# A change to a kernel

A Trainium2 kernel in raw Bass. Each change is traced through the code before it is run; then its result is given, and at the end why.

## The inputs

From the reference program:

~~~python
D_MODEL = 1024
BATCH = 1
SEQ = 256
DEPTH = 1
SSD_EXPAND = 2
D_INNER = SSD_EXPAND * D_MODEL
SSD_HEAD_DIM = 64
SSD_HEADS = D_INNER // SSD_HEAD_DIM
SSD_GROUPS = 8
SSD_STATE = 128
SSD_CONV = 5
SSD_CHUNK = 128
CONV_DIM = D_INNER + 2 * SSD_GROUPS * SSD_STATE
ATTN_HEAD_DIM = 64
ATTN_Q_HEADS = D_MODEL // ATTN_HEAD_DIM
ATTN_KV_HEADS = 4
ATTN_WIDTH = ATTN_Q_HEADS * ATTN_HEAD_DIM
KV_WIDTH = ATTN_KV_HEADS * ATTN_HEAD_DIM
WINDOW = 128
BLOCK = 128
N_BUCKETS = 32
MAX_DISTANCE = 128
D_FF = 4 * D_MODEL
EPS = 1e-6
IN_SPLITS = (D_INNER, CONV_DIM, 2 * SSD_HEADS, ATTN_WIDTH, KV_WIDTH, KV_WIDTH, 2 * D_MODEL)
N_IN = sum(IN_SPLITS)
GRID_W = 64
N_HEADS = 8
HEAD_DIM = 64
ATTN_WIDTH_2 = N_HEADS * HEAD_DIM
CONV_WIDTH = D_MODEL // 2
CONV_K = 3
WIN_ROWS_MAX = 8
WIN_COLS = 16
Q_COL_BLOCK = 16
KEY_COL_SPAN = 32
D_FF_2 = 4 * D_MODEL
NEG_INF = -1e30
PROJ_SPLITS = [ATTN_WIDTH_2, ATTN_WIDTH_2, ATTN_WIDTH_2, CONV_WIDTH, CONV_WIDTH, CONV_WIDTH, D_MODEL]
def setup_inputs(seed=0):
    out = dict(first_inputs(seed))
    for name, value in second_inputs(seed + 1).items():
        if name != "x":
            out[name + "_2"] = value
    return out
def setup_inputs(seed=0):
    import zlib
    import numpy as np
    out = dict(_drawn_inputs(seed))
    spreads = {}
    factors = {'attn_sink': 8.0,
     'norm1_g_2': 4.884,
     'q_norm_g_2': 64.0,
     'k_norm_g_2': 64.0,
     'norm2_g_2': 35.408,
     'rpb_2': 8.0}
    for name, (base, spread) in spreads.items():
        noise = np.random.default_rng([zlib.crc32(name.encode()), seed]).standard_normal(out[name].shape)
        drawn = base * np.exp(spread * noise) if base else spread * noise
        out[name] = __import__('jax').numpy.asarray(drawn.astype(out[name].dtype))
    for name, factor in factors.items():
        out[name] = (out[name] * factor).astype(out[name].dtype)
    return out
~~~

## The kernel

This version passes the check below. Parts that the changes do not touch are left out, as marked.

~~~python
import math
from contextlib import ExitStack
import concourse.bass as bass
from concourse import mybir
F32 = mybir.dt.float32
F32R = mybir.dt.float32r
I32 = mybir.dt.int32
ALU = mybir.AluOpType
ACT = mybir.ActivationFunctionType
AX_X = mybir.AxisListType.X
P = 128
TOK = 256
RT = TOK // P
D = 1024
# ... lines 15 to 21 left out
CONV_TAPS = 5
XBC = 4096
XBC_CHUNKS = XBC // 512
PAD = 2
XROW = TOK + 2 * PAD
# ... lines 27 to 69 left out
PARAMS = [
    ("ident", P), ("gain", 32), ("flip", P), ("tri", 4 * P), ("ssd_gain", 16), ("conv_w", 5 * 32), ("conv_b", 32),
# ... lines 72 to 74 left out
PARAM_AT = {}
for _name, _width in PARAMS:
    PARAM_AT[_name] = (sum(w for n, w in PARAMS[:len(PARAM_AT)]), _width)
PARAM_COLS = sum(w for _, w in PARAMS)
# ... lines 79 to 84 stand in the diff
SQUARES_AT = {30: (0,), 32: (1,), 33: (2, 3), 34: (4,), 35: (5,), 36: (6,), 37: (7,)}
STRETCHES = [
    ("q", S_Q, "feat", 2), ("kv", S_KV, "kv", 3), ("q", S_Q1, "feat", 2), ("xbc", S_XBC, "feat", 2),
    ("z", S_Z0, "tok", 2), ("xbc", S_XBC1, "feat", 14), ("z", S_Z, "tok", 6), ("gate", S_GATE, "tok", 8), ("ao", S_AO, "acc", 4), ("so", S_SO, "acc", 8),
# ... lines 89 to 100 left out
        before = sum(row[0] == name for row in table)
# ... lines 102 to 110 left out
def build(nc, w_stream, w_kv, x_in, params_in, table_in, onehot_in, gate_bias_in, post_in, rpb_in,
          rel_scratch, out):
    slots = slot_table()
    ctx = ExitStack()
    with ctx:
# ... lines 116 to 134 left out
        conv_w = param("conv_w").rearrange("p (t k) -> p t k", t=CONV_TAPS)
        conv_b = param("conv_b")
# ... lines 137 to 170 left out
        conv_in = [at(f"conv_in{i}", [P, 4, XROW], 141376 + 8256 * i) for i in range(2)]
        conv_acc = [at(f"conv_acc{i}", [P, 4, TOK], home) for i, home in enumerate((145536, 153792, 133120, 137216))]
        def acc_of(c):
            return conv_acc[c if c < 4 else c % 2]
        xtok_half = [at(f"xtok{i}", [P, RT, D], home) for i, home in enumerate((159584, 184160))]
        zg_half = [at(f"zg{i}", [P, RT, D], home) for i, home in enumerate((167776, 175968))]
        def xtok(rows, first, count):
            return xtok_half[first // D][:, rows, first % D:first % D + count]
        def zg(rows, first, count):
            return zg_half[first // D][:, rows, first % D:first % D + count]
# ... lines 181 to 238 left out
        ps = ctx.enter_context(nc.psum_tensor("ps", [P, 8, 512], F32))
        def sem(name):
            return ctx.enter_context(nc.semaphore(name))
        landed = [sem(f"piece_landed{i}") for i in range(RAW_RING)]
        hi_ready, lo_ready, piece_done = sem("hi_ready"), sem("lo_ready"), sem("piece_done")
        half_landed, half_lo = sem("half_landed"), sem("half_lo")
        quarter_hi = [sem(f"quarter_hi{i}") for i in range(2)]
        warm_ready = sem("warm_ready")
        filled = [sem(f"bank_filled{b}") for b in range(8)]
        drained = [sem(f"bank_drained{b}") for b in range(8)]
        act_chain, dve_chain = sem("act_chain"), sem("dve_chain")
        x_landed = [sem(f"x_landed{r}") for r in range(RT)]
        first_params_landed, params_landed, rel_landed = (
            sem("first_params_landed"), sem("params_landed"), sem("rel_landed"))
        row_one, rel_saved, bias1_landed = sem("row_one"), sem("rel_saved"), sem("bias1_landed")
        pads_zero, a_ready = sem("pads_zero"), sem("a_ready")
        ssq_ready, meansq_ready, root_ready = sem("ssq_ready"), sem("meansq_ready"), sem("root_ready")
        hn_ready, turned_hi, x_ready = sem("hn_ready"), sem("turned_hi"), sem("x_ready")
        dt_neg, dt_exp, adt_ready, state_scaled = sem("dt_neg"), sem("dt_exp"), sem("adt_ready"), sem("state_scaled")
        negmax_ready, exp_ready, prob_ready, ot_hi_ready = (
            sem("negmax_ready"), sem("exp_ready"), sem("prob_ready"), sem("ot_hi_ready"))
# ... lines 260 to 265 stand in the diff
        ndt_ready = sem("ndt_ready")
        decay_scaled, own_ready, x_state_ready = sem("decay_scaled"), sem("own_ready"), sem("x_state_ready")
        pool_chain = sem("pool_chain")
        adt_wide_ready, cum_hi_ready, tables_ready, cum_s_ready = (
            sem("adt_wide_ready"), sem("cum_hi_ready"), sem("tables_ready"), sem("cum_s_ready"))
        gated, gsq_ready, gmean_ready, groot_ready, y_normed = (
            sem("gated"), sem("gsq_ready"), sem("gmean_ready"), sem("groot_ready"), sem("y_normed"))
        gate_bias_landed, gate_bias_second, gate_bias_rest, gate_ready = (
            sem("gate_bias_landed"), sem("gate_bias_second"), sem("gate_bias_rest"), sem("gate_ready"))
        mixed_ready, post_landed = sem("mixed_ready"), sem("post_landed")
        lows_out, square_ready, ff_hi_ready, ff_ready = (
            sem("lows_out"), sem("square_ready"), sem("ff_hi_ready"), sem("ff_ready"))
        bias2_landed, bias2_masked = sem("bias2_landed"), sem("bias2_masked")
        hsum_ready, hmean_ready, hroot_ready, qk_normed = (
            sem("hsum_ready"), sem("hmean_ready"), sem("hroot_ready"), sem("qk_normed"))
        tap2_ready, conv2_ready, co_hi_ready, co_ready = (
            sem("tap2_ready"), sem("conv2_ready"), sem("co_hi_ready"), sem("co_ready"))
# ... lines 283 to 288 stand in the diff
            eng.wait_ge(drained[where[key][0]], where[key][1] + 1)
        def drain_of(key):
            return drained[where[key][0]], 1
        def bank(key):
# ... lines 293 to 295 left out
        def _(pe):
# ... lines 297 to 319 left out
            joined_later = ("q", "cb2", "cc2", "ch2")
            pair = [0]
            def stream_hi_first(s):
                name, form, chunk, part, opens, closes = slots[s]
                hi, lo = w_hi[s % SPLIT_RING], w_lo[s % SPLIT_RING]
                turned_first, key = hi_first[name]
                if form == "wide":
                    seen = set()
                    for kt, i in ((0, 0), (0, 1), (0, 2), (1, 0), (1, 1), (1, 2), (0, 3), (1, 3),
                                  (2, 0), (2, 1), (2, 2), (2, 3), (3, 0), (3, 1), (3, 2), (3, 3)):
                        k = 4 * part + kt
                        if kt not in seen:
                            seen.add(kt)
# ... lines 333 to 384 left out
            def stream_crossed(s, between=None):
                name, part = slots[s][0], slots[s][3]
                a_hi, a_lo = gathered[name]
                pe.wait_ge(lo_ready, s + 2)
                for r in range(RT):
                    for n in range(2):
                        b = 2 * n + r
                        for t in range(2):
                            hi, lo = split_home(s + t)
                            if between and (r, n, t) == (1, 1, 1):
                                between()
# ... lines 396 to 406 left out
            def stream_rows(s, bank0, norm, first_turned):
                name = slots[s][0]
# ... lines 409 to 471 left out
            def stream_wide(s, bank_of, together, between=None):
                name, form, chunk, part, opens, closes = slots[s]
                hi, lo = w_hi[s % SPLIT_RING], w_lo[s % SPLIT_RING]
                def cols(kt, i):
                    return slice(kt * 512 + i * P, kt * 512 + i * P + P)
                def highs(i):
                    if opens:
                        claim((name, chunk, i), bank_of(i))
                    for kt in range(4):
                        pe.matmul(ps[:, bank_of(i), :], hi[:, cols(kt, i)], ht[:, :, 4 * part + kt, :],
                                  start=opens and kt == 0, stop=False, skip_group_check=True)
                def lows(i):
                    for kt in range(4):
                        ins = pe.matmul(ps[:, bank_of(i), 0:TOK], lo[:, cols(kt, i)],
                                        ht_hi[:, 4 * part + kt, :], start=False, stop=closes and kt == 3,
                                        skip_group_check=True)
                    return ins
                for first in range(0, 4, together):
                    for i in range(first, first + together):
                        highs(i)
                    if first == 0:
                        pe.wait_ge(lo_ready, s + 1)
                    for i in range(first, first + together):
                        ins = lows(i)
                        if closes and i < 3:
                            ins.then_inc(*fill_of((name, chunk, i)))
                    if first == 0 and together == 2 and between:
                        between(s)
                ins.then_inc(piece_done, 1)
                if closes:
                    where[(name, chunk, 3)][2] = (piece_done, s + 1)
            def stream_kv(s):
                part, opens, closes = slots[s][3:]
# ... lines 505 to 529 left out
                    where[("kv", 0, 2)][2] = (piece_done, s + 1)
            def stream(s, between=None):
                name, form, chunk, part, opens, closes = slots[s]
                hi, lo = w_hi[s % SPLIT_RING], w_lo[s % SPLIT_RING]
                pe.wait_ge(hi_ready, s + 1)
# ... lines 535 to 542 stand in the diff
                pe.wait_ge(lo_ready, s + 1)
                if name in hi_first and chunk == 0 and form != "acc":
                    stream_hi_first(s)
                    return
# ... lines 547 to 585 left out
                for half in range(2):
# ... lines 587 to 609 left out
                    if half == 0 and between:
                        between(s)
# ... lines 612 to 813 left out
            for s in range(SLOTS):
# ... lines 815 to 874 left out
                if s == S_Q2 + 2:
# ... lines 876 to 879 left out
                    ins.then_inc(*fill_of("scale"))
# ... lines 881 to 925 left out
        def _(act):
# ... lines 927 to 931 left out
            def split_hi(s):
# ... lines 933 to 939 left out
                act.activation(split_home(s)[0][:, 0:width(s)], raw[s % RAW_RING][:, 0:width(s)],
                               ACT.Copy).then_inc(hi_ready, 1)
# ... lines 942 to 954 left out
            def turned_hi_gain(name, j, dest, column):
                ready(act, (name, j))
                for i in range(2):
                    ins = act.activation(dest[:, 2 * j + i, :],
                                         ps[:, bank((name, j)), i * TOK:i * TOK + TOK],
                                         ACT.Copy, scale=column(2 * j + i))
                ins.then_inc(turned_hi, 1)
            def mix_hi(j):
                for q in range(4):
                    ready(act, (f"mix{j}", q))
                    act.activation(ht_hi[:, 2 * q:2 * q + 2, :],
                                   ps[:, bank((f"mix{j}", q)), :].rearrange("p (a b) -> p a b", a=2),
                                   ACT.Copy).then_inc(turned_hi, 1)
            def post_squares(name, r, squared, count, between=None):
                for n in range(2):
                    if n and between:
                        between()
# ... lines 972 to 982 left out
                act.activation(root[:, row], ssq[:, 2 + r:3 + r], ACT.Sqrt, bias=rstd[:, row],
                               scale=1.0 / D).then_inc(root_ready, 1)
            def norm_rows_hi(j, r):
                for k in range(2):
                    ready(act, (f"norm{j}", r, k))
                    for i in range(4):
                        f = 4 * k + i
                        ins = act.activation(ht_hi[:, f, r * P:r * P + P],
                                             ps[:, bank((f"norm{j}", r, k)), i * P:i * P + P],
                                             ACT.Copy, scale=gain[:, j, f:f + 1])
                    ins.then_inc(turned_hi, 1)
            def first_copies():
                for r in range(RT):
                    ready(act, ("mi", 0, r))
                    act.activation(ff_tmp[r][:, :], ps[:, r, :], ACT.Copy).then_inc(lows_out, 1)
            def first_hi():
                for r in range(RT):
                    ready(act, ("ff0", r))
                    act.activation(ff_hi[:, 0:4, r * P:r * P + P], ps[:, 2 + r, :].rearrange("p (f t) -> p f t", f=4),
                                   ACT.Copy).then_inc(ff_hi_ready, 1)
            def exps(a, logit, first, sink):
                act.wait_ge(negmax_ready, first + a + 1)
                k = a % 2
                for h in range(4):
                    ins = act.activation(logit[k][:, h, :], logit[k][:, h, :], ACT.Exp,
                                         bias=soft[:, k, 1, h:h + 1], accum_out=soft[:, k, 3, h:h + 1])
# ... lines 1009 to 1011 left out
            def decay_exps(g, c):
# ... lines 1013 to 1016 left out
                act.activation(decay[g % 2][c][:, :, :], ps[:, 5, :].rearrange("p (h l) -> p h l", h=PER_GROUP),
                               ACT.Exp).then_inc(*drain_of(key))
            def values_hi(a):
                r, tile = a // 4, 2 * (a % 4)
                ready(act, ("a1o", a))
                act.activation(ot_hi[:, tile:tile + 2, r * P:r * P + P],
                               ps[:, 7, 0:2 * P].rearrange("p (h i) -> p h i", h=2),
                               ACT.Copy).then_inc(ot_hi_ready, 1)
            def conv_active(c):
# ... lines 1026 to 1028 left out
                dest = acc_of(c)[:, :, :] if c < 4 else bc[:, 4 * (c - 4):4 * (c - 4) + 4, :]
                act.activation(dest, acc_of(c)[:, :, :], ACT.Silu).then_inc(conv_silu, 1)
            def prob_out(name, a, half, prob_t):
                key = (name + "p", a, half)
                ready(act, key)
                act.activation(prob_t[a % 2][:, :, 2 * half:2 * half + 2, :],
                               ps[:, 6 + half, :].rearrange("p (j h i) -> p j h i", j=2, h=2),
                               ACT.Copy).then_inc(*drain_of(key))
            def feed_forward(name, c):
                first = 8 * (name == "mi2") + c
                for half in range(2):
                    b = 4 * (c % 2) + 2 * half
                    ready(act, (name, c, 2 * half)), ready(act, (name, c, 2 * half + 1))
                    if c > 1 or name == "mi2":
                        act.wait_ge(ff_ready, 2 * first - 3 + half)
                    act.activation(ff_sum[half][:, :, :], ps[:, b:b + 2, TOK:2 * TOK],
                                   ACT.Copy).then_inc(lows_out, 1)
                for half in range(2):
# ... lines 1047 to 1052 stand in the diff
                           accum_out=ssq[:, 0:1]).then_inc(ssq_ready, 1)
            act.wait_ge(meansq_ready, 2)
            act.wait_ge(ssq_ready, 1)
            act.activation(root[:, 0:1], ssq[:, 0:1], ACT.Sqrt, bias=rstd[:, 0:1], scale=1.0 / D).then_inc(root_ready, 1)
# ... lines 1057 to 1059 left out
            act.activation(root[:, 1:2], ssq[:, 1:2], ACT.Sqrt, bias=rstd[:, 1:2], scale=1.0 / D).then_inc(root_ready, 1)
            act.wait_ge(first_params_landed, 16)
            for j in range(4):
                turned_hi_gain("norm0", j, ht_hi, lambda f: gain[:, 0, f:f + 1])
                if j == 0:
                    act.wait_ge(half_landed, 16)
                    act.activation(w_hi[0][:, 512:1024], raw[0][:, 512:1024], ACT.Copy).then_inc(quarter_hi[1], 1)
                    act.wait_ge(landed[0], 16)
                    act.activation(w_hi[0][:, 1024:], raw[0][:, 1024:], ACT.Copy).then_inc(hi_ready, 1)
            split_hi(1)
            for s in range(SLOTS):
                if 0 <= s - 28 < GROUPS:
# ... lines 1072 to 1076 left out
                    act.activation(cb[:, :, :], ps[:, 7, 0:2 * P].rearrange("p (c l) -> p c l", c=2),
                                   ACT.Copy).then_inc(*drain_of(key))
# ... lines 1079 to 1084 left out
                if 0 <= s - 28 < GROUPS - 1:
                    g = s - 27
                    if g == 1:
                        act.wait_ge(cum_s_ready, 1)
                    else:
# ... lines 1090 to 1095 stand in the diff
                    act.activation(rel_row[:, :], ps[0:Q_HEADS, 4, :], ACT.Copy).then_inc(*drain_of("rel"))
                if s == 1:
                    act.wait_ge(params_landed, 16)
                    act.activation(a_pos[:, :], param("a_log"), ACT.Exp).then_inc(a_ready, 1)
                if name == "q" and closes and chunk:
                    for half in range(2):
                        ready(act, ("q", 1, 2 * half)), ready(act, ("q", 1, 2 * half + 1))
                        b, f = WIDE_Q[2 * half], 4 + 2 * half
                        act.activation(q_t[:, f:f + 2, ::-1], ps[:, b:b + 2, TOK:2 * TOK],
                                       ACT.Copy, scale=HD ** -0.5).then_inc(later_lows, 1)
                elif name == "q" and closes:
                    for half in range(2):
                        ready(act, ("q", chunk, half))
                        f = 4 * chunk + 2 * half
                        act.activation(q_t[:, f:f + 2, ::-1],
                                       ps[:, bank(("q", chunk, half)), :].rearrange("p (a b) -> p a b", a=2),
                                       ACT.Copy, scale=HD ** -0.5).then_inc(*drain_of(("q", chunk, half)))
                if name == "kv" and closes:
                    ready(act, ("kv", 0, 0))
                    act.activation(k_t[:, :, :], ps[:, bank(("kv", 0, 0)), :].rearrange("p (a b) -> p a b", a=2),
                                   ACT.Copy).then_inc(*drain_of(("kv", 0, 0)))
                if s == S_KV + 3:
                    act.wait_ge(dt_neg, 1)
                    act.activation(dtw[:, 2], dtw[:, 1], ACT.Exp).then_inc(dt_exp, 1)
                    for r in range(RT):
                        act.activation(v_tok[:, r, :], ps[:, 6 + r, 0:256], ACT.Copy).then_inc(*drain_of(("kv", 0, 1 + r)))
                if 0 <= s - 10 < 8:
                    values_hi(s - 10)
                if s in TURN_AT:
                    c = TURN_AT[s]
                    if c == 0:
                        act.wait_ge(ndt_ready, 1)
                    for r in range(RT):
# ... lines 1129 to 1131 left out
                        act.activation(dest, ps[:, bank(("turn", c, r)), :],
                                       ACT.Copy).then_inc(*drain_of(("turn", c, r)))
                for c in SILU_AT.get(s, ()):
                    conv_active(c)
                if s == 9:
                    ready(act, "sums")
                    act.activation(sums[:, :, :], ps[:, 7, 0:4 * HEADS].rearrange("p (a b) -> p a b", a=4),
                                   ACT.Exp).then_inc(*drain_of("sums"))
                if 0 <= s - 8 < 8:
                    exps(s - 8, logit1, 0, True)
                if name == "xbc" and closes:
                    c = chunk
                    k = c % 2
                    if c == 0:
                        act.wait_ge(pads_zero, 1)
                    if c >= 2:
# ... lines 1148 to 1165 stand in the diff
                if s == 16:
                    conv_active(0), conv_active(1)
                    emptied(act, ("z", 0, 0)), emptied(act, ("z", 0, 1))
                    act.activation(zg(all_rows, 0, 512), zg(all_rows, 0, 512), ACT.Silu).then_inc(z_first_silu, 1)
                if s == 18:
                    ready(act, "cum")
                    act.activation(cum_hi[:, :, :], ps[:, 6, :].rearrange("p (u l) -> p u l", u=4),
                                   ACT.Copy).then_inc(cum_hi_ready, 1)
                if 0 <= s - 29 < GROUPS:
                    key = ("state", s - 29)
                    ready(act, key)
                    act.activation(state[:, :, :], ps[:, 7, :].rearrange("p (a b) -> p a b", a=2),
                                   ACT.Copy).then_inc(*drain_of(key))
                if 0 <= s - 28 < GROUPS:
                    decay_exps(s - 28, 1)
                if 0 <= s - 28 < GROUPS:
# ... lines 1182 to 1185 left out
                    for c in range(RT):
                        for h in range(PER_GROUP):
                            ins = act.activation(skipped[g % 2][:, c, h * HD:h * HD + HD],
                                                 xtok(c, g * GW + h * HD, HD), ACT.Copy,
                                                 scale=own_skip[:, c, 4 * g + h:4 * g + h + 1])
                    ins.then_inc(skip_ready, 1)
                if s == 31:
                    for c in (2, 3):
                        emptied(act, ("z", c, 0)), emptied(act, ("z", c, 1))
                    act.activation(zg_half[1][:, :, :], zg_half[1][:, :, :], ACT.Silu).then_inc(z_last_silu, 1)
# ... lines 1196 to 1203 left out
                if s == 26:
                    act.wait_ge(cum_ready, 1)
                    for c in range(RT):
                        for j in range(PER_GROUP):
                            ins = act.activation(cum_l[c][:, :, j, :], cum[:, 2 * c:2 * c + 2, :], ACT.Identity,
                                                 scale=quad[:, 2 + j:3 + j], bias=quad[:, 6 + j:7 + j])
                    ins.then_inc(tables_ready, 1)
                if name == "z" and closes:
                    for r in range(RT):
                        key = ("z", chunk, r)
                        ready(act, key)
                        act.activation(zg(r, chunk * 512, 512), ps[:, bank(key), :],
                                       ACT.Silu if chunk == 1 else ACT.Copy).then_inc(*drain_of(key))
# ... lines 1217 to 1256 left out
                if name in ("q2", "k2") and closes:
# ... lines 1258 to 1260 left out
                    for r in range(RT):
                        key = (name, 0, r)
                        scale = row_scale[:, 0, r:r + 1]
                        ready(act, key)
                        link(act.activation(qk2[:, r, part_of * 512:part_of * 512 + 512],
                                            ps[:, bank(key), :], ACT.Copy, scale=scale))
                        if part_of or r:
                            act.wait_ge(hsum_ready, 2 * part_of + r)
                        act.activation(ff_tmp[0][:, :], ps[:, bank(key), :],
                                       ACT.Square, scale=scale).then_inc(*drain_of(key))
# ... lines 1271 to 1273 left out
                if name == "v2" and closes:
                    for r in range(RT):
                        ready(act, ("v2", 0, r))
                        act.activation(v2[:, r, :], ps[:, bank(("v2", 0, r)), :],
                                       ACT.Copy, scale=row_scale[:, 0, r:r + 1]).then_inc(*drain_of(("v2", 0, r)))
                if s == 93:
                    for j in range(4):
                        key = ("qk", j)
                        ready(act, key)
                        act.activation(qk2_t[:, 2 * j:2 * j + 2, ::-1 if j < 2 else 1],
                                       ps[:, bank(key), :].rearrange("p (a b) -> p a b", a=2),
                                       ACT.Copy, scale=qk_gain[:, j // 2:j // 2 + 1]).then_inc(*drain_of(key))
                if 0 <= s - 95 < 4:
                    exps(s - 95, logit2, 8, False)
                if 0 <= s - 97 < 4:
# ... lines 1289 to 1291 left out
                    act.activation(o2_hi[:, 2 * g:2 * g + 2, r * P:r * P + P],
                                   ps[:, 7, 0:2 * P].rearrange("p (h i) -> p h i", h=2),
                                   ACT.Copy).then_inc(ot_hi_ready, 1)
                if name in ("cb2", "cc2", "ch2") and closes:
                    dest = {"cb2": cb2, "cc2": cc2, "ch2": ch2}[name]
                    for i in range(4):
                        ready(act, (name, 0, i))
                        act.activation(dest[:, i, :, :], ps[:, i, :].rearrange("p (h t) -> p h t", h=2),
                                       ACT.Copy).then_inc(*drain_of((name, 0, i)))
# ... lines 1301 to 1303 left out
                if s == S_CH2 + 2:
                    act.wait_ge(gated2, 1)
                    for i in range(4):
                        act.activation(acc2[:, i, :], z2[:, i, 1:1 + TOK], ACT.Copy,
                                       scale=conv_w2[:, 1, i:i + 1]).then_inc(tap2_ready, 1)
                if s == S_CH2 + 4:
                    act.wait_ge(conv2_ready, 1)
                    act.activation(co_hi[:, :, :], acc2[:, :, :], ACT.Copy).then_inc(co_hi_ready, 1)
                if name == "g2" and closes:
                    for r in range(RT):
# ... lines 1314 to 1318 left out
                        act.activation(gates2[:, r, chunk * 512:chunk * 512 + 512], ps[:, bank(key), :],
                                       ACT.Sigmoid, scale=row_scale[:, 0, r:r + 1]).then_inc(*drain_of(key))
# ... lines 1321 to 1331 left out
        def _(dve):
# ... lines 1333 to 1374 left out
            def turned_lo_gain(name, j, hi, lo, column):
# ... lines 1376 to 1382 left out
                ins.then_inc(*drain_of((name, j)))
            def mix_lo(j):
                for q in range(4):
# ... lines 1386 to 1388 left out
                    dve.tensor_tensor(ht_lo[:, 2 * q:2 * q + 2, :],
                                      ps[:, bank(key), :].rearrange("p (a b) -> p a b", a=2),
                                      ht_hi[:, 2 * q:2 * q + 2, :].bitcast(F32),
                                      ALU.subtract).then_inc(*drain_of(key))
            def post_norm(name, which, r, between=None):
                row = slice(r, r + 1)
                half_first = name == "wo" and r == 1
                def scaled_by_gain(n):
                    cols = slice(n * 512, n * 512 + 512)
                    dve.tensor_tensor(hn[:, r, cols], ps[:, 2 * n + r, :], g_post[:, which, cols],
                                      ALU.mult).then_inc(*drain_of((name, n, r)))
# ... lines 1400 to 1417 left out
                for n in range(2):
# ... lines 1419 to 1421 left out
                    for at0 in (n * 512, n * 512 + 256):
                        cols = slice(at0, at0 + 256)
                        dve.scalar_tensor_tensor(x[:, r, cols], hn[:, r, cols], rstd[:, row],
                                                 x[:, r, cols], ALU.mult, ALU.add).then_inc(x_ready, 1)
# ... lines 1426 to 1481 left out
            def softmax_max(name, a, logit, bias):
# ... lines 1483 to 1485 left out
                for half in range(2):
                    key = (name + "s", a, half)
                    ready(dve, key)
                    dve.scalar_tensor_tensor(logit[k][:, 2 * half:2 * half + 2, :],
                                             ps[:, 4 + half, :].rearrange("p (h j) -> p h j", h=2),
                                             HD ** -0.5, bias(half), ALU.mult,
                                             ALU.add).then_inc(*drain_of(key))
# ... lines 1493 to 1495 left out
            def values_lo(a):
                r, tiles = a // 4, slice(2 * (a % 4), 2 * (a % 4) + 2)
                dve.wait_ge(ot_hi_ready, a + 1)
                dve.tensor_tensor(ot_lo[:, tiles, r * P:r * P + P],
                                  ps[:, 7, 0:2 * P].rearrange("p (h i) -> p h i", h=2),
                                  ot_hi[:, tiles, r * P:r * P + P].bitcast(F32),
                                  ALU.subtract).then_inc(*drain_of(("a1o", a)))
# ... lines 1503 to 1551 left out
            def minus_log():
                f, z, p = dtw[:, 1], dtw[:, 3], dtw[:, 5]
                link(dve.scalar_tensor_tensor(p, p, 1.0, z, ALU.add, ALU.mult))
                dve.scalar_tensor_tensor(ndt[:, :, :], p, -2.0, f, ALU.mult, ALU.add).then_inc(ndt_ready, 1)
            def conv_taps(c, tiles):
                k = c % 2
                done = {}
                for n, tap in enumerate((0, 1, 3, 4)):
                    for i in tiles:
                        f = 4 * c + i
                        if n == 0:
                            dve.wait_ge(conv_tap0, 4 * c + i + 1)
# ... lines 1564 to 1576 left out
            def ssd_choose(g, c):
                ready(dve, ("decay", g, c, 0)), ready(dve, ("decay", g, c, 1))
                both = [ps[:, 5 + d, :].rearrange("p (h l) -> p h l", h=PER_GROUP) for d in range(2)]
                dve.copy_predicated(both[0], tri[:, 2].bitcast(I32).unsqueeze(1).to_broadcast([P, PER_GROUP, P]),
                                    both[1]).then_inc(*drain_of(("decay", g, c, 1)))
# ... lines 1582 to 1609 left out
            def own_terms(g):
# ... lines 1611 to 1614 left out
                for c in range(RT):
                    ins = dve.scalar_tensor_tensor(own_skip[:, c, heads], dt[:, c, HEADS + 4 * g:HEADS + 4 * g + 4],
                                                   own_cb[:, g, c:c + 1], param("d_skip")[:, heads],
                                                   ALU.mult, ALU.add)
                ins.then_inc(own_ready, 1)
            def ssd_gate(g):
# ... lines 1621 to 1627 left out
                ins.then_inc(*drain_of(("off", g)))
                dve.wait_ge(x_state_ready, 2 * (g + 1))
                dve.wait_ge(skip_ready, g + 1)
                dve.tensor_tensor(own, ps[:, 4, :].rearrange("p (c f) -> p c f", c=2), skipped[g % 2][:, :, :], ALU.add).then_inc(*drain_of(("y", g)))
                emptied(dve, ("off", g))
                emptied(dve, ("y", g))
                link(dve.tensor_tensor(own, own, y_off[:, :, :], ALU.add))
# ... lines 1635 to 1641 left out
            def gate_bias(chunk):
                for r in range(RT):
# ... lines 1644 to 1646 left out
                    dve.tensor_tensor(v, ps[:, bank(key), :], v, ALU.add).then_inc(*drain_of(key))
            def decay_tables():
                dve.wait_ge(cum_hi_ready, 1)
                dve.tensor_tensor(cum_lo[:, :, :], ps[:, 6, :].rearrange("p (u l) -> p u l", u=4),
                                  cum_hi[:, :, :].bitcast(F32), ALU.subtract).then_inc(*drain_of("cum"))
                link(dve.tensor_scalar(cum_sign[:, :, :], cum_hi[:, :, :].bitcast(F32), quad[:, 0:1], None, ALU.mult))
                emptied(dve, "cum")
                dve.scalar_tensor_tensor(cum[:, :, :], cum_lo[:, :, :], quad[:, 1:2], cum_sign[:, :, :],
                                         ALU.mult, ALU.add).then_inc(cum_ready, 1)
            def feed_forward(name, c):
                first = 8 * (name == "mi2") + c
                for half in range(2):
                    v = ff_sum[half]
                    dve.wait_ge(lows_out, 2 * first + half + 1)
                    for i in range(2):
                        key = (name, c, 2 * half + i)
                        dve.tensor_tensor(v[:, i, :], ps[:, bank(key), 0:TOK], v[:, i, :],
                                          ALU.add).then_inc(*drain_of(key))
# ... lines 1665 to 1672 left out
            def mix(j, dest, first, second):
                for r in range(RT):
                    for n in range(2):
# ... lines 1676 to 1680 left out
                        dve.tensor_tensor(own, ps[:, 2 * n + r, :], own, ALU.mult).then_inc(*drain_of(key))
                        emptied(dve, key)
                        emptied(dve, (first, n, r))
                        dve.tensor_tensor(a, a, b, ALU.add).then_inc(mixed_ready, 1)
            def gate_first(name, dest, half):
                for r in range(RT):
                    for n in range(2):
                        ready(dve, (name, n, r))
                        v = dest[:, r, half * D + n * 512:half * D + n * 512 + 512]
                        dve.tensor_tensor(v, ps[:, 2 * n + r, :], v, ALU.mult).then_inc(*drain_of((name, n, r)))
# ... lines 1691 to 1706 left out
            for s in range(SLOTS):
# ... lines 1708 to 1721 left out
                name, form, chunk, part, opens, closes = slots[s]
                if s == 0:
                    dve.wait_ge(params_landed, 16)
                if name == "kv" and closes:
                    for r in range(RT):
                        ready(dve, ("kv", 0, 1 + r))
                    link(dve.tensor_tensor(dtw[:, 0], ps[:, 6:8, 256:KV_COLS - 256],
                                           param("dt_bias").unsqueeze(1).to_broadcast([P, RT, 2 * HEADS]), ALU.add))
                    dve.scalar_tensor_tensor(dtw[:, 1], dtw[:, 0], -1.0, dtw[:, 0], ALU.mult,
                                             ALU.min).then_inc(dt_neg, 1)
                if name == "q" and closes and chunk:
                    for half in range(2):
                        dve.wait_ge(later_lows, half + 1)
                        for i in range(2 * half, 2 * half + 2):
                            v = q_t[:, 4 + i, ::-1]
                            dve.scalar_tensor_tensor(v, ps[:, WIDE_Q[i], 0:TOK], HD ** -0.5, v, ALU.mult,
                                                     ALU.add).then_inc(*drain_of(("q", 1, i)))
# ... lines 1739 to 1747 left out
                    conv_taps(TAPS_AT[s - 1], (2, 3))
                if 0 <= s - 8 < 8 and s in SILU_AT:
                    softmax_divide(s - 8, logit1, 0, True)
                if s == 7:
# ... lines 1752 to 1760 stand in the diff
                    emptied(dve, "sums")
                    for i in range(2):
                        ins = dve.tensor_tensor(sums[:, 2 + i, :], sums[:, 2 + i, :],
                                                dt[:, 1 - i, (1 - i) * HEADS:(1 - i) * HEADS + HEADS], ALU.mult)
                    ins.then_inc(state_scaled, 1)
                if s == 16:
# ... lines 1767 to 1772 stand in the diff
                    decay_tables()
                if name == "gate" and closes and chunk != 1:
                    if chunk == 0:
                        dve.wait_ge(gate_bias_landed, 32)
# ... lines 1777 to 1795 left out
                if s == S_MI - 1:
                    dve.wait_ge(post_landed, 48)
                    post_norm("wo", 0, 0)
                    def between():
                        split_lo(S_MI + 1)
                        norm_rows_lo(1, 0)
                    post_norm("wo", 0, 1, between)
# ... lines 1803 to 1821 left out
                if s == S_Q2 + 2:
                    ready(dve, "scale")
                    dve.tensor_copy(scale_row[:, 0, :], ps[:, 4, 0:TOK]).then_inc(*drain_of("scale"))
                    emptied(dve, "scale")
                    link(dve.tensor_tensor(scale_row[:, 1, :], scale_row[:, 0, :], scale_row[:, 0, :], ALU.mult))
                if name in ("q2", "k2") and closes:
                    part_of = 0 if name == "q2" else 1
                    for r in range(RT):
                        emptied(dve, (name, 0, r))
                        o = (2 * part_of + r) * HEADS2
                        dve.tensor_reduce(hstat[:, 0, o:o + HEADS2],
                                          ff_tmp[0][:, :].rearrange("p (h d) -> p h d", h=HEADS2), AX_X,
                                          ALU.add).then_inc(hsum_ready, 1)
# ... lines 1835 to 1845 left out
                if 0 <= s - 97 < 4:
# ... lines 1847 to 1849 left out
                    dve.tensor_tensor(o2_lo[:, 2 * g:2 * g + 2, r * P:r * P + P],
                                      ps[:, 7, 0:2 * P].rearrange("p (h i) -> p h i", h=2),
                                      o2_hi[:, 2 * g:2 * g + 2, r * P:r * P + P].bitcast(F32),
                                      ALU.subtract).then_inc(*drain_of(("a2o", a)))
# ... lines 1854 to 1862 left out
                if s == S_CH2 + 2:
                    dve.wait_ge(pads_zero, 2)
                    for name_of, v, power in (("cc2", cc2, 1), ("ch2", ch2, None), ("cb2", cb2, 0)):
                        for i in range(4):
                            emptied(dve, (name_of, 0, i))
                        link(dve.tensor_tensor(v[:, :, 0, :], v[:, :, 0, :], v[:, :, 1, :], ALU.add))
# ... lines 1869 to 1877 left out
                if s == S_CH2 + 3:
                    for i in range(4):
                        dve.wait_ge(tap2_ready, i + 1)
                        for tap in (0, 2):
                            link(dve.scalar_tensor_tensor(acc2[:, i, :], z2[:, i, tap:tap + TOK],
                                                          conv_w2[:, tap, i:i + 1], acc2[:, i, :],
                                                          ALU.mult, ALU.add))
# ... lines 1885 to 1910 left out
        def _(pool):
# ... lines 1912 to 1921 left out
            for i in range(2):
                for edge in (0, PAD + TOK):
                    ins = pool.memset(conv_in[i][:, :, edge:edge + PAD], 0.0)
            ins.then_inc(pads_zero, 1)
            emptied(pool, "rel")
            pool.dma_start(rel_scratch, rel_row[:, :]).then_inc(rel_saved, 16)
            pool.wait_ge(rel_saved, 16)
# ... lines 1929 to 1934 stand in the diff
                for i in range(RT):
                    pool.tensor_tensor(x_state[:, i, :].rearrange("p (h d) -> p h d", h=4),
                                       xtok(1 - i, g * GW, GW).rearrange("p (h d) -> p h d", h=4),
                                       sums[:, 2 + i, 4 * g:4 * g + 4].unsqueeze(2).to_broadcast([P, 4, HD]),
# ... lines 1939 to 1941 left out
            pool.tensor_scalar(cum_s[0][:, :, :], cum[:, :, :], quad[:, 10:11], quad[:, 18:19],
                               ALU.mult, ALU.add).then_inc(cum_s_ready, 1)
# ... lines 1944 to 1976 left out
            for r in range(RT):
                v = bias2[:, r, :, :].rearrange("p h (a b) -> p (h a) b", b=GRID_W)
                pool.tensor_tensor(v, v, mask2.unsqueeze(1).to_broadcast([P, 4 * HEADS2, GRID_W]),
                                   ALU.add).then_inc(bias2_masked, 1)
# ... lines 1981 to 1984 left out
def packed(inputs):
# ... lines 1986 to 2022 left out
    par = {
# ... lines 2024 to 2026 left out
        "conv_w": f["conv_w"].reshape(CONV_TAPS, 32, P).transpose(2, 0, 1).reshape(P, -1),
        "conv_b": feat(f["conv_b"]),
# ... lines 2029 to 2067 left out
~~~

## The check

Each version is built for the chip and then run in the instruction-level simulator with its race detector on. The run must end, and the outputs must be finite and agree with the reference within bounds. A version can fail by a data race, a semaphore race, a deadlock, NaN or inf, wrong values, a read of memory that it has not written, or a refusal by the build. The simulator fills memory that was never written with NaN and refuses most reads of bytes that still belong to an earlier tile.

## Change 1, to the kernel above

~~~diff
--- before.py
+++ after.py
@@ -79,6 +79,7 @@
 FIRST_PARAMS = P + 32
 TURN_AT = {18: 0, 19: 1, 20: 2, 21: 3, 22: 4, 24: 5}
 WIDE_Q = (4, 5, 2, 3)
+XBC_JOINED = 4
 SILU_AT = {19: (2, 3), 21: (4,), 23: (5,), 25: (6,)}
 TAPS_AT = {9: 0, 13: 1, 15: 2, 17: 3, 19: 4, 21: 5, 23: 6, 25: 7}
 LAST_TAPS = 26
@@ -260,6 +261,7 @@
         conv_tap0, conv_tapped, conv_silu, z_first_silu = (
             sem("conv_tap0"), sem("conv_tapped"), sem("conv_silu"), sem("z_first_silu"))
         z_last_silu, skip_ready = sem("z_last_silu"), sem("skip_ready")
+        xbc_joined = sem("xbc_joined")
         conv_scaled, gated2 = sem("conv_scaled"), sem("gated2")
         later_lows = sem("later_lows")
         cum_ready = sem("cum_ready")
@@ -283,6 +285,9 @@
         scale_ready, wide_ready = sem("scale_ready"), sem("wide_ready")
         out_saved = sem("out_saved")
         uses, fills, where = [0] * 8, [0] * 8, {}
+        xbc_low = zg_half[0][:, :, 512:1024].rearrange("p r (a t) -> p r a t", a=2)
+        def xbc_bank(c, i):
+            return i if c == 0 else (i + 2) % 4
         def ready(eng, key):
             eng.wait_ge(*where[key][2])
         def emptied(eng, key):
@@ -535,8 +540,8 @@
                 if form == "wide" and chunk:
                     stream_wide(s, lambda i: 4 * (chunk % 2) + i, 2 if closes else 4)
                     return
-                if name in joined_later:
-                    stream_wide(s, lambda i: (WIDE_Q if name == "q" else range(4))[i], 2, between)
+                if name in joined_later or name == "xbc" and chunk < XBC_JOINED:
+                    stream_wide(s, lambda i: WIDE_Q[i] if name == "q" else xbc_bank(chunk, i), 2, between)
                     if name == "q" and closes:
                         pair[0] ^= 1
                     return
@@ -1047,6 +1052,11 @@
                     act.wait_ge(square_ready, 2 * first + half - 1)
                     act.activation(ff_hi[:, 4 * c + 2 * half:4 * c + 2 * half + 2, :], ff_sum[half][:, :, :],
                                    ACT.Copy).then_inc(ff_hi_ready, 1)
+            def middle_tap(c):
+                for i in range(4):
+                    f = 4 * c + i
+                    act.activation(acc_of(c)[:, i, :], conv_in[c % 2][:, i, PAD:PAD + TOK], ACT.Identity,
+                                   scale=conv_w[:, 2, f:f + 1], bias=conv_b[:, f:f + 1]).then_inc(conv_tap0, 1)
             act.preload_act_table(ACT.Sqrt)
             act.wait_ge(x_landed[0], 16)
             act.activation(x[:, 0, 0:512], x_first[:, 0, 0:512], ACT.Square,
@@ -1090,6 +1100,9 @@
                         ready(act, ("decay", g - 2, 1, 1))
                     act.activation(cum_s[g % 2][:, :, :], cum[:, :, :], ACT.Identity, scale=quad[:, 10 + g:11 + g],
                                    bias=quad[:, 18 + g:19 + g]).then_inc(cum_s_ready, 1)
+                if s and slots[s - 1][0] == "xbc" and slots[s - 1][5] and slots[s - 1][2] < XBC_JOINED:
+                    act.wait_ge(xbc_joined, 2 * slots[s - 1][2] + 2)
+                    middle_tap(slots[s - 1][2])
                 name, form, chunk, part, opens, closes = slots[s]
                 if s == 0:
                     ready(act, "rel")
@@ -1148,18 +1161,25 @@
                         act.wait_ge(conv_tapped, 4 * (c - 1))
                     if c in (4, 5):
                         ready(act, ("turn", c - 4, 1))
-                    for half in range(2):
+                    for half in range(2) if c < XBC_JOINED else ():
+                        ready(act, ("xbc", c, 2 * half)), ready(act, ("xbc", c, 2 * half + 1))
+                        b = xbc_bank(c, 2 * half)
+                        act.activation(conv_in[k][:, 2 * half:2 * half + 2, PAD:PAD + TOK], ps[:, b:b + 2, 0:TOK],
+                                       ACT.Copy)
+                        if c:
+                            act.wait_ge(xbc_joined, 2 * c - 1 + half)
+                        for i in range(2 * half, 2 * half + 2):
+                            act.activation(xbc_low[:, i // 2, i % 2, :], ps[:, xbc_bank(c, i), TOK:2 * TOK],
+                                           ACT.Copy).then_inc(*drain_of(("xbc", c, i)))
+                    for half in range(2) if c >= XBC_JOINED else ():
                         key = ("xbc", c, half)
                         ready(act, key)
                         act.activation(conv_in[k][:, 2 * half:2 * half + 2, PAD:PAD + TOK],
                                        ps[:, bank(key), :].rearrange("p (a b) -> p a b", a=2),
                                        ACT.Copy).then_inc(*drain_of(key))
-                    for i in range(4):
-                        if i % 2 == 0:
-                            emptied(act, ("xbc", c, i // 2))
-                        f = 4 * c + i
-                        act.activation(acc_of(c)[:, i, :], conv_in[k][:, i, PAD:PAD + TOK], ACT.Identity,
-                                       scale=conv_w[:, 2, f:f + 1], bias=conv_b[:, f:f + 1]).then_inc(conv_tap0, 1)
+                    if c >= XBC_JOINED:
+                        emptied(act, ("xbc", c, 0)), emptied(act, ("xbc", c, 1))
+                        middle_tap(c)
                 if 0 <= s - 9 < 8:
                     prob_out("a1", s - 9, 0, prob_t1)
                     prob_out("a1", s - 9, 1, prob_t1)
@@ -1752,9 +1772,9 @@
                     log_exponent()
                 if s == 8:
                     log_ratio()
-                if s == 11:
+                if s == 15:
                     log_series(range(LOG1P_TERMS, LOG1P_TERMS // 2, -1))
-                if s == 12:
+                if s == 16:
                     log_series(range(LOG1P_TERMS // 2, 0, -1))
                     minus_log()
                 if s == 10:
@@ -1767,6 +1787,7 @@
                     dve.tensor_copy(adt_wide[:, :, :, :], adt[:, :, :].rearrange("p c (d h) -> p (c d) h", d=2)
                                     .unsqueeze(2).to_broadcast([P, 4, 4, HEADS]))
                     dve.memset(ndt_wide[:, :, 0:2, :], 0.0)
+                    dve.wait_ge(ndt_ready, 1)
                     dve.tensor_copy(ndt_wide[:, :, 2:4, :], ndt[:, :, :].rearrange("p c (d h) -> p (c d) h", d=2)
                                     .unsqueeze(2).to_broadcast([P, 4, 2, HEADS])).then_inc(adt_wide_ready, 1)
                 if s == 18:
@@ -1929,6 +1950,11 @@
             pool.dma_start(bias1[:, :, :], bass.AP(tensor=rel_scratch.tensor, offset=0,
                                                    ap=[[1, P], [REL_W, Q_HEADS], [1, BIAS_W]])
                            ).then_inc(bias1_landed, 16)
+            for c in range(XBC_JOINED):
+                for half in range(2):
+                    emptied(pool, ("xbc", c, 2 * half)), emptied(pool, ("xbc", c, 2 * half + 1))
+                    v = conv_in[c % 2][:, 2 * half:2 * half + 2, PAD:PAD + TOK]
+                    pool.tensor_tensor(v, v, xbc_low[:, half, :, :], ALU.add).then_inc(xbc_joined, 1)
             def state_inputs(g):
                 if g:
                     ready(pool, ("state", g - 1))
~~~

### Trace

1. The hunks, in order.
 - `XBC_JOINED = 4`: xbc chunks 0 to 3 take a new path.
 - New semaphore `xbc_joined`.
 - `xbc_low`, a view of `zg_half[0][:, :, 512:1024]`, and `xbc_bank(c, i)`: banks 0,1,2,3 for c = 0, otherwise 2,3,0,1.
 - PE `stream`: xbc chunks below 4 go to `stream_wide`, four banks, keys `("xbc", c, 0..3)`.
 - ACT: `middle_tap(c)` is factored out and, for c < 4, moved to the slot after the closing one, behind `xbc_joined`.
 - ACT closing branch: highs copied to `conv_in`, lows to `xbc_low`.
 - DVE: log series moved from slots 11 and 12 to 15 and 16; a `dve.wait_ge(ndt_ready, 1)` added.
 - Pool: a join loop ahead of the `state_inputs` definition.

2. Shapes. `zg_half[0]` is [P, 2, 1024] F32; columns 512:1024 give [P, 2, 512], rearranged with a=2 to [P, 2, 2, 256]. ACT writes `xbc_low[:, i // 2, i % 2, :]`, [P, 256], from `ps[:, b, 256:512]`. Pool reads `xbc_low[:, half, :, :]`, [P, 2, 256], against `conv_in[...][:, 2*half:2*half+2, 2:258]`, also [P, 2, 256]. All fit. Pool touches only SBUF; the Trainium skill's PSUM page bars GpSimd from PSUM, and here ACT moves the lows first. The ACT copy `ps[:, b:b + 2, 0:TOK]` has b = 0,2 for c = 0 and 2,0 after, so adjacent banks hold: i = 0,1 gives 2,3 and i = 2,3 gives 0,1.

3. Does a bank half hold what ACT takes for it? `highs` writes `ps[:, bank, :]` with `ht[:, :, 4*part+kt, :]`, two planes of 256 columns: w_hi·ht_hi in 0:256, w_hi·ht_lo in 256:512. `lows` adds w_lo·ht_hi into 0:256. The sum of the halves is the full product; Pool adds it. The value is right, as the "q" chunk 1 path also sums 0:TOK and TOK:2*TOK.

4. `where` and fill. `fill_of` is given for i < 3 on the closing pass, and i = 3 takes `(piece_done, s + 1)`. With `together` = 2 the groups are (0,1) and (2,3); `ready` on all four keys is therefore met. The claim for `(name, chunk, i)` waits for the previous user of that bank: the body is partly left out, but each key's drain increments `drain_of(key)` once, after the last read, because the low copy follows the high copy on ACT. The high copy carries no increment; both are PSUM reads by one engine, in a strict FIFO. The drain fires on the second's completion; ACT works in order, so the first read has passed.

5. Is the high copy visible to Pool? Pool waits `emptied(("xbc", c, 2*half))` and `2*half+1`. These are increments on the low copies, issued after the high copy to `conv_in`. The high copy itself has no increment. ACT is in order, and a later instruction's completion is taken to cover an earlier one; the file relies on this form elsewhere, as with `turned_hi_gain`, where two activations share one increment on the last. A write at distance two is before the increment. This closes.

6. Reuse of `xbc_low` between chunks. Chunk c half h waits `xbc_joined >= 2c - 1 + h`: c = 1, half 0: 1, which is Pool's join of c = 0 half 0; half 1: 2. For c = 3: 5 and 6, joins (2,0), (2,1). Pool reads each half before the overwrite. Pool's next pass waits the new drains. WAR closes.

7. Who else has bytes of `zg_half[0]` columns 512:1024? `zg_half` homes are 167776 and 175968; each 8192 bytes per partition, 167776 to 175968. `xtok_half[0]` is 159584 to 167776. `zg(r, chunk*512, 512)` with chunk 1 writes 512:1024 at the z chunk 1 closing. Slot table from STRETCHES: q 2 (0-1), kv 3 (2-4), q 2 (5-6), xbc 2 (7-8), z 2 (9-10), xbc 14 (11-24), z 6 (25-30). So z chunk 0 closes at slot 10, z chunk 1 at 26. XBC chunks close at 8, 12, 14, 16, 18, 20, 22, 24. Chunk 3 closes at 16, its join is over before `middle_tap(3)` at slot 17 on ACT, which waits `xbc_joined >= 8`. z chunk 1 at 26 follows on ACT. z chunk 0 uses columns 0:512, and the s == 16 Silu too. Disjoint.

8. Earlier tenants of 167776+4·512… in that region: do the first-phase buffers (lines 137 to 170) overlap? Left out. `conv_in` at 141376 and 149632, each 4·260·4 = 4160 bytes; `conv_acc` 145536, 153792, 133120, 137216. The deciding lines for 169824 to 171872 and 173920 to 175968 before slot 8 are left out. Previously the first writer was z chunk 0 at slot 10 for columns 0:512 and slot 26 for 512:1024. The series moved later, 15 and 16, concerns `dtw`, whose home is also unprinted.

9. ACT wait order against Pool. `middle_tap(0)` runs at s = 9 on ACT, waiting `xbc_joined >= 2`. Pool's loop stands after the `bias1` DMA: it waits `rel_saved`, itself fed by `rel` drained at ACT s = 0. No cycle. For c = 3, `middle_tap(3)` at ACT s = 17 waits Pool, which needs drains from ACT s = 16. But is anything in Pool before 'state_inputs' (or the loop) dependent later? Shown preceding lines are memsets, `pads_zero`, rel. No cycle.

10. `conv_in[k]` reuse: c = 2 at slot 14 waits `conv_tapped >= 4*(c-1)` = 4; conv_taps(0) follows `conv_tap0` from ACT s = 9, and TAPS_AT has 9: 0, with the second half at DVE s = 10. c = 1: middle at s = 13, TAPS_AT 13. c = 2: 15, 15. c = 3: 17, 17. These match the deferred taps already. DVE at s = 9 waits `conv_tap0`, ACT s = 9 gives it. For c = 4, ACT s = 18 waits `conv_tapped >= 12`, taps of 2 at DVE 15 and 16: 12 in all. Fine. Does `acc_of` collide? `conv_acc[2]`, `[3]` are not reused by a later chunk's taps; c = 4 uses `conv_acc[0]` after `conv_active(0)` at s = 16.

11. `conv_active(0), conv_active(1)` at ACT s = 16 wait (left-out lines) on taps of 1, DVE at 13 and 14. DVE at 15 holds the series and taps of 2; no dependence of those on ACT s = 16.

12. `ndt_ready`. `minus_log` now sits at DVE s = 16. ACT's wait is at s = 18 (`TURN_AT[18]` = 0). The `s == 16` block for `ndt_wide` follows `minus_log` in the text, since s == 16 for the series precedes `s == 10` and then `s == 16`. `dve.wait_ge(ndt_ready, 1)` is met by the preceding DVE instruction, so no hang. But `minus_log` writes `ndt` on DVE; the reader now waits its completion. Does any earlier reader need `ndt` or `dtw`? `dt` is read at s = 10; it comes from ahead of the log (partly out). The `sums` block at s == 10 reads `dt`, from `log_exponent`'s source or from the series?

13. Correct the question of step 12: `minus_log` makes `ndt` = -2·p + f. `adt` and `dt` in the s == 10 block are read at old slot 10, before the old slots 11 and 12, so they never depended on the series. The order remains. A reader of `ndt` between 12 and 16 would show; the printed reader is DVE at 16.

14. PE banks at slots 7 to 16: wide takes 0 to 3. Among other tenants at that time: softmax uses 4, 5, `prob_out` 6, 7, values 7. With c = 0 at slots 7,8 opening on banks 0,1,2,3: q chunk 1 (slots 5,6) uses WIDE_Q 4,5,2,3, whose drains are by DVE; the claim covers that. c = 1 opens at slot 11 after z at 9,10; claim waits z's drains by ACT s = 10. c = 4 (slots 17,18) goes the old path, two banks after `pair`; claims again order it.

15. `pair`: the old xbc path may flip `pair[0]` for each chunk; the wide branch flips only for q. Skipping four flips is an even number, leaving parity for c = 4 as before; in between, z chunk 0 comes after one skipped flip, which the claims make only a matter of speed. `xbc_bank` swaps for c ≥ 1, which suits that pair.

16. Weighing. The riskiest new access is the early use of `zg_half[0]` columns 512:1024 at slot 8, long before z chunk 1; its reuse closes by `act.wait_ge(xbc_joined, 2 * c - 1 + half)` and its end by `middle_tap(3)`'s `xbc_joined >= 8`. What earlier tenant sits there is in lines left out. No printed line fails, so the forecast is a pass, with that residue of doubt.

Verdict before the run: it passes the check (chance of passing: 69 in 100).

### Result

The version passed the check. It also gave the right result on a Trainium2 chip.

## Why change 1 passed

A near version failed with a data race:

~~~text
RaceCondition: Single-core race (core 0)
READ(ndt_111) without proper synchronization with prior op WRITE(ndt_111) which is DVE instruction #267, but this READ is only synchronized with DVE instructions through #266.
Prior Instruction I-7980 : DVE TensorScalarPtr wait:S[dve_chain]>=96 out=[dt.float32@ndt_111_set:[[128, 128], [1, 128]]] in=[dt.float32@dtw_91_set+640:[[768, 128], [1, 128]], -2, dt.float32@dtw_91_set+128:[[768, 128], [1, 128]]] op0=AluOpType.mult reverse0=False op1=AluOpType.add reverse1=False apply_transpose=False is_tensor_scalar_addr=False is_scalar_tensor_tensor=True is_tensor_tensor_scan=False negate_second_output=False  update:S[ndt_ready]++1
[cut]
~~~

From that version to this one:

~~~diff
--- before.py
+++ after.py
@@ -1788,4 +1788,5 @@
                                     .unsqueeze(2).to_broadcast([P, 4, 4, HEADS]))
                     dve.memset(ndt_wide[:, :, 0:2, :], 0.0)
+                    dve.wait_ge(ndt_ready, 1)
                     dve.tensor_copy(ndt_wide[:, :, 2:4, :], ndt[:, :, :].rearrange("p c (d h) -> p (c d) h", d=2)
                                     .unsqueeze(2).to_broadcast([P, 4, 2, HEADS])).then_inc(adt_wide_ready, 1)
~~~

The easiest place to break is the DVE read of `ndt`. The change moves `minus_log()` to `s == 16`, the same slot as the `tensor_copy` that reads `ndt[:, :, :]` into `ndt_wide`. The write ends in `.then_inc(ndt_ready, 1)` and is not wrapped in `link`; nor is either DVE op printed between it and the read, so no wait on `dve_chain` covers it there. Only the added `dve.wait_ge(ndt_ready, 1)`, directly before that copy, orders the read.

The near version differs by that one line. Its message names the write as DVE instruction #267, which updates `ndt_ready`, and says the read is synchronized only through #266. The reader's own instruction is cut; likely it is that `tensor_copy`, the DVE reader that the added line guards.

Before the change the write ran at `s == 12`, four slots earlier. Waits in the DVE work between likely covered it; which one is not printed.

The deciding rule follows from the message and the one-line difference: program order on VectorE does not order a read after a write. The Trainium skill's VectorE page agrees that a same-engine read after write needs a semaphore, but it measured that one intervening DVE op removes the staleness. Here the `adt_wide` copy and the `memset` stand between, so harm on a chip from the near version is unclear, and no chip run of it is shown.

The trace in hindsight. The forecast was right. Step 12 decided the fragile point: it saw `minus_log` and the `ndt` reader meet in slot 16 and closed it with "the reader now waits its completion". It did not say why the wait is needed, namely that the write increments only `ndt_ready` and not the chain, and step 16 ranked `xbc_low` as the riskiest access instead.

Step 13 is false in one detail: it puts a read of `adt` in the `s == 10` block. That block, printed whole across the diff and the kernel, reads `sums` and `dt`, not `adt`; the printed read of `adt` is the `adt_wide` copy at `s == 16`, after the old slots 11 and 12. So its argument from slot order holds for `dt` alone, and where `adt` is written is in lines left out. 

Step 8 left the earlier tenants of 169824 to 171872 and 173920 to 175968 open; the pass settles that for the simulator, and the right result on the chip agrees. Step 4 (the claim), step 12 (the source of `dt`) and step 15 (the old flips of `pair`) rested on left-out lines.

To carry over. When a producer is moved next to its reader on the same VectorE queue, check that something orders the read behind the write, for example a wait on a semaphore which that write, or a later VectorE compute instruction ahead of the reader, increments, or an explicit drain; a chain semaphore that neither the write nor a later instruction ahead of the reader increments cannot cover it.
